# A change to a kernel

A Trainium2 kernel in raw Bass for eight cores. Each change is traced through the code before it is run; then its result is given, and at the end why.

## The inputs

From the reference program:

~~~python
D_MODEL = 1024
BATCH = 8
SEQ = 2048
DEPTH = 4
DEC_BATCH = 128
DEC_SEQ = 8
PAST_LEN = 16384
PAGE_SIZE = 128
D_MIX = D_MODEL
HEAD_DIM = 64
D_A = 3 * D_MIX // 8
D_B = 3 * D_MIX // 8
D_C = D_MIX - D_A - D_B
N_HEADS_B = D_B // HEAD_DIM
CONV_A_WIDTH = 3
CONV_C_WIDTH = 31
CHUNK = 128
D_PLE = 256
D_FF = -(-8 * D_MODEL // (3 * 256)) * 256
D_IN = 3 * D_A + 2 * D_B + 2 * D_C
SPLITS = [D_A, 2 * D_A, 3 * D_A, 3 * D_A + D_B, 3 * D_A + 2 * D_B]
EPS = 1e-6
kernel_name = 'hybrid_shortconv_chunkmlp_conformer_step'
def setup_inputs(seed: int = 0) -> dict:
    key = jax.random.key(seed)
    ks = jax.random.split(key, 32)
    f32 = jnp.float32
    def nrm(k, shape, scale):
        return jax.random.normal(k, shape, f32) * scale
    def gain(k, shape):
        return 1.0 + 0.1 * jax.random.normal(k, shape, f32)
    return {
        'x_prompt': nrm(ks[0], (BATCH, SEQ, D_MODEL), 1.0),
        'x_sample': nrm(ks[1], (DEC_BATCH, DEC_SEQ, D_MODEL), 1.0),
        'state_conv_a': nrm(ks[2], (DEPTH, DEC_BATCH, CONV_A_WIDTH - 1, D_A), 0.5),
        'state_conv_c': nrm(ks[3], (DEPTH, DEC_BATCH, CONV_C_WIDTH - 1, D_C), 0.5),
        'p_prompt': nrm(ks[4], (DEPTH, BATCH, SEQ, D_PLE), 1.0),
        'p_sample': nrm(ks[5], (DEPTH, DEC_BATCH, DEC_SEQ, D_PLE), 1.0),
        'g_mix': gain(ks[6], (DEPTH, D_MODEL)),
        'w_in': nrm(ks[7], (DEPTH, D_MODEL, D_IN), D_MODEL ** -0.5),
        'conv_a_w': nrm(ks[8], (DEPTH, CONV_A_WIDTH, D_A), CONV_A_WIDTH ** -0.5),
        'ln_b_g': gain(ks[9], (DEPTH, D_B)),
        'ln_b_b': nrm(ks[10], (DEPTH, D_B), 0.02),
        'w_s': nrm(ks[11], (DEPTH, N_HEADS_B, CHUNK, CHUNK), CHUNK ** -0.5),
        'b_s': gain(ks[12], (DEPTH, N_HEADS_B, CHUNK)),
        'conv_c_w': nrm(ks[13], (DEPTH, CONV_C_WIDTH, D_C), CONV_C_WIDTH ** -0.5),
        'conv_c_b': nrm(ks[14], (DEPTH, D_C), 0.02),
        'ln_c_g': gain(ks[15], (DEPTH, D_C)),
        'ln_c_b': nrm(ks[16], (DEPTH, D_C), 0.02),
        'g_out_a': gain(ks[17], (DEPTH, D_A)),
        'g_out_b': gain(ks[18], (DEPTH, D_B)),
        'g_out_c': gain(ks[19], (DEPTH, D_C)),
        'w_out': nrm(ks[20], (DEPTH, D_MIX, D_MODEL), D_MIX ** -0.5),
        'g_ffn': gain(ks[21], (DEPTH, D_MODEL)),
        'w_gate': nrm(ks[22], (DEPTH, D_MODEL, D_FF), D_MODEL ** -0.5),
        'w_up': nrm(ks[23], (DEPTH, D_MODEL, D_FF), D_MODEL ** -0.5),
        'w_down': nrm(ks[24], (DEPTH, D_FF, D_MODEL), D_FF ** -0.5),
        'g_ple': gain(ks[25], (DEPTH, D_MODEL)),
        'w_ple_gate': nrm(ks[26], (DEPTH, D_MODEL, D_MODEL), D_MODEL ** -0.5),
        'w_ple_proj': nrm(ks[27], (DEPTH, D_PLE, D_MODEL), D_PLE ** -0.5),
        'g_final': gain(ks[28], (D_MODEL,)),
    }
~~~

## The kernel

This version passes the check below. Parts that the changes do not touch are left out, as marked.

~~~python
import numpy as np
from contextlib import ExitStack
import concourse.bass as bass
import concourse.mybir as mybir
from concourse.bass_utils import run_bass_kernel_spmd
F32 = mybir.dt.float32
BF16 = mybir.dt.bfloat16
FP16 = mybir.dt.float16
ALU = mybir.AluOpType
AF = mybir.ActivationFunctionType
DEPTH = 4
D = 1024
# ... lines 13 to 15 left out
NP = 2
U = 544
HB = 272
TP = 2 * U
NVL = 53
NV = NVL * DEPTH + 8
SBUF_LO = 16512
# ... lines 23 to 83 left out
class Node:
    __slots__ = ("id", "opts", "units", "pre", "nxt", "npre", "lst", "bufs", "port", "table", "nbytes",
                 "eng", "start", "fin", "seq", "est", "peidx", "isdma", "hot", "out", "prio", "val", "vc", "marks", "small", "width", "bank", "tag", "chain")
def dims_of(ap):
    return [(int(s), int(n)) for s, n in ap.ap]
class Graph:
# ... lines 90 to 101 left out
    def cells(self, ap):
        t = ap.tensor
        base = self.bases.get(t.name)
        if base is None:
# ... lines 106 to 127 left out
        for o in offs:
            a = base + (f0 + o) * esz
# ... lines 130 to 182 left out
    def add(self, opts, units, port=False, table=0, nbytes=0, isdma=False, out=False, hot=0.0, small=False, after=()):
# ... lines 184 to 188 left out
        n.port = port
# ... lines 190 to 192 left out
        n.eng = None
# ... lines 194 to 198 left out
        n.small = small
# ... lines 200 to 218 left out
        for p in after:
# ... lines 220 to 233 left out
    def plan(self):
# ... lines 235 to 256 left out
        for n in reversed(nodes):
            d = n.opts[0][1]
            lst = n.start if n.peidx >= 0 else big
            if n.isdma:
                d += DMA_LAT + (1000.0 if n.small else n.nbytes / DMA_RATE + 1500.0)
# ... lines 262 to 388 left out
        while left:
# ... lines 390 to 419 left out
            n.eng = e
# ... lines 421 to 438 left out
            if n.isdma:
                if n.small:
# ... lines 441 to 456 left out
            for m in n.nxt:
                m.npre -= 1
                if m.npre == 0:
                    est = 0.0
                    me = m.opts[0][0]
                    for p, off in m.pre.items():
                        if p.isdma:
                            la = 0.0
                        elif p.eng == "pe":
# ... lines 466 to 468 left out
                        elif p.eng == me:
# ... lines 470 to 477 left out
            for b in n.bufs:
                b.left -= 1
                if b.left == 0:
# ... lines 481 to 483 left out
                    for q in b.nodes:
                        if q.isdma:
                            last[("d", q.id)] = q
                        elif q.eng not in last or last[q.eng].seq < q.seq:
                            last[q.eng] = q
# ... lines 489 to 498 left out
    def link(self, nds):
# ... lines 500 to 509 left out
        def place(n):
            e = n.eng
            kn = clock[e]
            for k, (fn, ops, pre, off) in enumerate(n.units):
# ... lines 514 to 521 left out
                for p, raw in req:
# ... lines 523 to 527 left out
                    else:
                        pe_ = p.eng
# ... lines 530 to 609 left out
def build_program():
# ... lines 611 to 615 left out
    xin = din("xin", [NP, 128, 8, TP])
# ... lines 617 to 623 left out
    wsS = din("wsS", [DEPTH, 32, 6, 32])
# ... lines 625 to 639 left out
    nvp_o = dout("nvp")
    nvs_o = dout("nvs")
    es = ExitStack()
    with es:
        bases = {}
        top = [SBUF_LO]
        def sb_at(name, shape, dt, off):
            t = nc.alloc_sbuf_tensor_at(name, list(shape), dt, offset=off)
            bases[t.name] = off
            n = 1
            for s in shape[1:]:
                n *= s
            assert off + n * (4 if dt == F32 else 2) <= SBUF_HI, (name, off)
            return t
        def sb(name, shape, dt):
# ... lines 655 to 657 left out
            off = top[0]
            top[0] += (n + 31) // 32 * 32
            return sb_at(name, shape, dt, off)
        H = sb("H", [128, 8, TP], F32)
        nb0 = top[0]
        UREG = 7 * 4 * HB * 2
        NF = sb("NF", [128, 2, 7, 4, HB], FP16)
        NFB = sb_at("NFB", [128, 2, 7, 4, HB], BF16, nb0)
        NBH = [sb_at("NBH%d" % u, [128, 8, U], FP16, nb0 + u * UREG) for u in range(2)]
        NBT = [sb_at("NB%d" % u, [128, 8, U], BF16, nb0 + u * UREG) for u in range(2)]
        tail = 8 * U * 2
        GP = sb_at("GP", [128, 16, 180], BF16, nb0 + tail)
        MS = sb_at("MS", [128, 6, 32], BF16, nb0 + tail + 5760)
        G = sb_at("G", [128, 2, 8, 136], BF16, nb0 + UREG + tail)
        PT = sb_at("PT", [128, 2, TP], BF16, nb0 + UREG + tail)
        BS = sb_at("BS", [128, 3, 160], F32, nb0 + UREG + tail + 4352)
        x0 = top[0]
        XB = 7 * 11 * TP * 2
        ACTT = sb("ACTT", [128, 7, 11, 2, HB], FP16)
        ACTB = sb_at("ACTB", [128, 7, 11, 2, HB], BF16, x0)
        o = x0
        XA = []
        for i in range(3):
            XA.append(sb_at("XA%d" % i, [128, 554], FP16, o))
            o += 1120
        DG = sb_at("DG", [128, 9, 128], FP16, o)
        o += 2304
        XG0 = sb_at("XG0", [128, 8, U], FP16, o)
        UB = sb_at("UB", [128, 3 * TP + 32], F32, o)
        o += 13184
        XG1 = sb_at("XG1", [128, 8, U], FP16, o)
        YB = sb_at("YB", [128, 3 * TP + 32], F32, o)
        o += 13184
        VG = sb_at("VG", [128, 4, 384], F32, o)
        YA0 = sb_at("YA0", [128, TP + 32], F32, o)
        o += 6144
        CO = sb_at("CO", [128, 16, 136], F32, o)
        YA1 = sb_at("YA1", [128, 2 * TP + 32], F32, o)
        XG2 = sb_at("XG2", [128, 8, U], FP16, o)
        o += 8704
        VN = sb_at("VN", [128, 10, 384], BF16, o)
        o += 7680
        TZ = sb_at("TZ", [128, 10240], BF16, o)
        YC = sb_at("YC", [128, 2, 8, 136], F32, o)
        XG3 = sb_at("XG3", [128, 8, U], FP16, o + 8704)
        o += 20480
        MP = sb_at("MP", [128, 6, 128], BF16, o)
        o += 1536
        GH = sb_at("GH", [128, 16, 4, 8], BF16, o)
        o += 1024
        BST = sb_at("BST", [128, 10, 8], F32, o)
# ... lines 709 to 715 stand in the diff
        VEC = sb("VEC", [128, NV], F32)
        CARG = sb("CARG", [128, DEPTH, 16, 4], BF16)
        CARA = sb("CARA", [128, DEPTH, 3, 2, 5, 2], F32)
        HA = sb("HA", [128, 3, 2, 4, 2], F32)
        GS = sb("GS", [128, 192], F32)
        ONES = sb("ONES", [128, 128], BF16)
        EPSC = sb("EPSC", [128, 1], F32)
        NEGH = sb("NEGH", [128, 1], F32)
        IDN = sb("IDN", [128, 128], FP16)
        RBS = [sb("RB%d" % i, [128, U], FP16) for i in range(2)]
        TFS = [sb("TF%d" % i, [128, 288], F32) for i in range(6)]
        SQS = [sb("SQ%d" % i, [128, U], BF16) for i in range(4)]
        W2S = []
        while top[0] + 2208 <= SBUF_HI and len(W2S) < 6:
            W2S.append(sb("W%d" % len(W2S), [128, 552], F32))
        PS = es.enter_context(nc.psum_tensor("PS", [128, 8, 512], F32))
        g = Graph(bases)
        psp = g.pool("ps", [PS[:, i, :] for i in range(8)], 2, [PS[:, i:i + 2, :] for i in range(0, 8, 2)])
        rbp = g.pool("rb", [t[:] for t in RBS], 1)
        tfp = g.pool("tf", [t[:] for t in TFS], 3)
        w2p = g.pool("w2", [t[:] for t in W2S], 1)
        sqp = g.pool("sq", [t[:] for t in SQS], 3)
        ringp = [0]
        rviews = {}
        def ring(nbytes, shape, dt, name):
            if ringp[0] + nbytes > RINGB:
                ringp[0] = 0
            off = ringp[0]
            ringp[0] += nbytes
            if dt is None:
                return rview(off, shape, BF16, name + "b"), rview(off, shape, FP16, name + "h")
            return rview(off, shape, dt, name)
        def rview(off, shape, dt, name):
            key = (off, tuple(shape), dt, name)
            if key not in rviews:
                rviews[key] = sb_at("%s_%d" % (name, len(rviews)), [128] + list(shape), dt, ring0 + off)
            return rviews[key]
        def size(ap):
            n = 1
            for s, k in dims_of(ap)[1:]:
                n *= k
            return n
        def vcol(l, off, j=0):
            c = l * NVL + off + j
            return VEC[:, c:c + 1]
        def dma(out, in_, nbytes, eng="sp", isout=False, small=False, hot=0.0, after=()):
            d = {"sp": 550.0, "act": 680.0, "pool": 700.0}[eng]
            return g.add([(eng, d)], [(lambda e, o, i: e.dma_start(out=o, in_=i), [out], [in_], d)],
                         nbytes=nbytes, isdma=True, out=isout, small=small, hot=hot, after=after)
        def mm(items, n_, bank=0):
            units = []
            tot = 0.0
            for (o, lh, rh, st, sp_, w) in items:
                d = max(w / 2.4 + 2.5, 56.0)
                units.append((lambda e, o, a, b, st=st, sp_=sp_: e.matmul(o, a, b, start=st, stop=sp_, skip_group_check=True),
                              [o], [lh, rh], d))
                tot += d
            n = g.add([("pe", tot)], units)
            if items[0][3]:
                n.width = n_
# ... lines 776 to 788 left out
        def copy(out, in_, n, engs=("act", "dve")):
            cost = {"act": 171.0 + 0.832 * n, "dve": 154.0 + 1.04 * n, "pool": 100.0 + 1.2 * n}
            fn = {"act": lambda e, o, i: e.activation(o, i, AF.Copy), "dve": lambda e, o, i: e.tensor_copy(o, i),
                  "pool": lambda e, o, i: e.tensor_copy(o, i)}
            return g.add([(q, cost[q]) for q in engs], [(fn, [out], [in_], 0.0)], port="pool" in engs)
# ... lines 794 to 797 left out
        def tt(out, a, b, op, n, engs=("dve",), fast=False, port=True):
# ... lines 799 to 801 left out
        def stt(out, a, s, b, op0, op1, n, port=True):
# ... lines 803 to 809 left out
        def ts(out, a, s1, s2, op0, op1, n, engs=("dve",)):
# ... lines 811 to 820 left out
        def memset(ap, v, n, eng="pool"):
            return g.add([(eng, 100.0 + 0.6 * n)], [(lambda e, o: e.memset(o, v), [ap], [], 0.0)], port=True)
# ... lines 823 to 825 left out
        def square(out, in_, n, engs=("act",), fast=False):
# ... lines 827 to 840 left out
        both = lambda v: v[:, :, 0:HB]
        BB = (0, 1)
        x0 = [dma(H[:, kc:kc + 2, 0:U], xin[0, :, kc:kc + 2, 0:U], 919142) for kc in range(0, 8, 2)]
        x1 = []
        dma(VEC[:], vec, 128 * NV * 4, eng="act")
        memset(ONES[:], 1.0, 64)
        memset(IDN[:], 1.0, 64)
        for sg_, pat in ((1, [[-1, 128]]), (-1, [[1, 128]])):
            g.add([("pool", 300.0)], [(lambda e, o, i, sg_=sg_, pat=pat: e.affine_select(o, i, pat, ALU.is_ge, 0.0, base=0, channel_multiplier=sg_),
# ... lines 850 to 857 left out
        for kc in range(0, 8, 2):
            x1.append(dma(H[:, kc:kc + 2, U:TP], xin[0, :, kc:kc + 2, U:TP], 919142, after=x0))
        def norm_stats(srcs, inv_n, addlv=2, half=False, sqe=("act", "pool")):
            sqs = []
            b = ps2()
            k = len(srcs)
            left = [k >> addlv if addlv and k % (1 << addlv) == 0 else (k + 1) // 2 if addlv else k]
            tot = left[0]
            def feed(q):
                for h in range(2):
                    mm([(b(bank(h, HB), sub=h), ONES[:], q(lambda v, h=h: v[:, h * HB:(h + 1) * HB]), left[0] == tot, left[0] == 1, HB)], HB, bank=h)
                left[0] -= 1
            for i, s in enumerate(srcs):
                q = Buf(sqp)
                square(q(), s, U, engs=sqe)
                sqs.append((q, 0))
                while len(sqs) >= 2 and sqs[-1][1] == sqs[-2][1] < addlv:
                    b2, kk = sqs.pop()
                    a2, kk = sqs.pop()
                    tt(a2(), a2(), b2(), ALU.add, U, engs=("dve", "pool"), fast=True)
                    sqs.append((a2, kk + 1))
                if sqs[-1][1] == addlv or i == k - 1:
                    feed(sqs.pop()[0])
            assert left[0] == 0 and not sqs
            ln = act(b(both, sub=BB), b(both, sub=BB), AF.Ln, U, scale=inv_n, bias=EPSC[:, 0:1])
            rb = Buf(rbp if half else w2p)
            ln.chain = act(rb(wide2, sub=BB), b(both, sub=BB), AF.Exp, U, scale=-0.5)
            return rb
        def normed(srcs, gcols, dsts, inv_n, addlv=2, split=False, stage=None):
            rb = norm_stats(srcs, inv_n, addlv, stage is not None, sqe=("act", "pool") if stage is not None else MSQ)
            sh = (lambda v: v.rearrange("p (h n) -> p h n", n=HB)) if split else (lambda v: v)
            if stage is not None:
                k0 = len(srcs) - NST
                for s, gc, t in zip(srcs[:k0], gcols, stage):
                    act(t, s, AF.Copy, U, scale=gc)
                for t, d_ in zip(stage[:k0], dsts):
                    tt(d_, sh(t), rb(sh, sub=BB), ALU.mult, U, fast=True)
                for s, gc, d_ in list(zip(srcs, gcols, dsts))[k0:]:
                    stt(d_, sh(s), gc, rb(sh, sub=BB), ALU.mult, ALU.mult, U)
                return
            for s, gc, d_ in zip(srcs, gcols, dsts):
                stt(d_, sh(s), gc, rb(lambda v: sh(v[:, 0:U]), sub=(0, 1)), ALU.mult, ALU.mult, U)
        def norm_nf(u, l):
            g.tag = "nf" + str(u)
            normed([H[:, kc, u * U:(u + 1) * U] for kc in range(8)], [vcol(l, 8, kc) for kc in range(8)],
                   [NFB[:, u, 2 * (kc // 4):2 * (kc // 4) + 2, kc % 4, :] for kc in range(8)], 1.0 / D, addlv=ADDLV, split=True,
                   stage=[(XG3 if u else XG0)[:, kc, :] for kc in range(8)])
            t = NF[:, u]
            x = NFB[:, u]
            n = 4 * HB
            tt(t[:, 4], x[:, 1], x[:, 0], ALU.subtract, n, fast=True)
            tt(t[:, 5], x[:, 3], t[:, 4], ALU.subtract, n, fast=True)
            tt(t[:, 1], x[:, 3], x[:, 1], ALU.subtract, n, fast=True)
            tt(t[:, 6], x[:, 2], t[:, 5], ALU.subtract, n, fast=True)
        def norm_nb(u, src, cols, stage, ks=tuple(range(8))):
# ... lines 913 to 927 stand in the diff
        def wload(src, nfree, shape, dt, name, total=None):
            t = ring(total or nfree * 2, shape, dt, name)
            return t
        def layer(hf, l):
            lastp = hf == NP - 1
            first = hf == 0 and l == 0
            late = x1[3:] if first else ()
            tz_src = wTZ[l]
            wc = []
            for j in range(2):
                t = ring(4096, [8, 256], BF16, "WC")
                dma(t[:], wC[l, j], 1048576, eng="pool", after=x0[1 + 2 * j:2 + 2 * j] if first else ())
                wc.append(t)
            dma(HA[:], sa[l, hf], 24576, small=True, after=late)
            dma(GH[:], sg[l, hf], 262144, eng="pool", hot=20000.0, after=late)
# ... lines 943 to 956 stand in the diff
                copy(GP[:, :, 40:44], CARG[:, l], 64, engs=("pool", "act"))
            act(GP[:, :, 0:40].rearrange("p g (s b) -> p g b s", b=5)[:, :, 0:4, :], GH[:], AF.Copy, 512, scale=2.0)
            taps = VEC[:, l * NVL + 32:l * NVL + 41].unsqueeze(2).to_broadcast([128, 9, 128])
            g.add([("dve", 1360.0), ("pool", 2950.0)], [(lambda e, o, i, x: e.tensor_tensor(o, i.unsqueeze(1).to_broadcast([128, 9, 128]), x, ALU.mult),
                                                        [DG[:]], [IDN[:], taps], 0.0)], port=True)
            rs = ps_()
            items = []
            for hp in range(3):
                for hh in range(2):
                    h = 2 * hp + hh
                    items.append((rs(lambda v, hp=hp, hh=hh: v[hh * 64:(hh + 1) * 64, hp * 160:hp * 160 + 128]),
                                  ONES[:, 0:64], MP[:, h, :], hp == 0, True, 128))
            for hp in range(3):
                for hh in range(2):
                    h = 2 * hp + hh
                    items.append((rs(lambda v, hp=hp, hh=hh: v[hh * 64:(hh + 1) * 64, hp * 160 + 128:hp * 160 + 160]),
                                  ONES[0:32, 0:64], MS[0:32, h, :], False, True, 32))
            def rowsums():
                g.tag = "rowsums"
                mm(items, 480)
                for hp in range(3):
                    stt(BS[:, hp, :], rs(lambda v, hp=hp: v[:, hp * 160:(hp + 1) * 160]), vcol(l, 44, hp), BS[:, hp, :],
                        ALU.mult, ALU.add, 160)
            def c_part(u):
                g.tag = "c_part" + str(u)
                nb = NBT[u]
                for h, (c0, n) in enumerate(((0, 288), (288, 256))):
                    for j in range(2):
                        bg_ = ps_()
                        mm(group(bg_(lambda v, n=n: v[:, 0:n]), [wc[j][:, kc, 128:256] for kc in range(8)],
                                 [nb[:, kc, c0:c0 + n] for kc in range(8)], n), n)
                        bv = ps_()
                        mm(group(bv(lambda v, n=n: v[:, 0:n]), [wc[j][:, kc, 0:128] for kc in range(8)],
                                 [nb[:, kc, c0:c0 + n] for kc in range(8)], n), n)
                        t = Buf(tfp)
                        act(t(lambda v, n=n: v[:, 0:n]), bg_(lambda v, n=n: v[:, 0:n]), AF.Tanh, n, scale=0.5)
                        k0 = u * 64 + h * 32
                        stt(G[:, j, :, k0:k0 + 32], t(lambda v: v[:, 0:256].rearrange("p (t q) -> p q t", q=8)), 1.0,
                            bv(lambda v: v[:, 0:256].rearrange("p (t q) -> p q t", q=8)), ALU.add, ALU.mult, 256, port=False)
                        if h == 0:
                            k1 = (j * 2 + u) * 32
                            stt(GS[:, k1:k1 + 32], t(lambda v: v[:, 256:288]), 1.0, bv(lambda v: v[:, 256:288]), ALU.add, ALU.mult, 32, port=False)
                            copy(G[:, j, :, 128 + u * 4:132 + u * 4].rearrange("p q s -> p s q"),
                                 GS[:, k1:k1 + 32].rearrange("p (s q) -> p s q", q=8), 32, engs=("pool", "act"))
                        elif lastp and u == 1:
                            stt(GS[:, 128 + j * 32:160 + j * 32], t(lambda v: v[:, 224:256]), 1.0, bv(lambda v: v[:, 224:256]), ALU.add, ALU.mult, 32, port=False)
            gin, yin = [], []
            def relay_in():
                g.tag = "relay_in"
                ts(GS[:], GS[:], 0.5, None, ALU.mult, None, 192, engs=("pool",))
                dma(gso[l, hf], GS[:], 98304, isout=True, small=True)
                gin.append([dma(GP[p * 16:(p + 1) * 16, :, 44:180], G[:, :, p, :], 69632, small=True, eng=("sp", "act")[p % 2]) for p in range(8)])
                copy(GP[:, :, 4:40:5], GP[:, :, 172:180], 128, engs=("pool", "act"))
                if not lastp:
                    copy(CARG[:, l], GP[:, :, 168:172], 64, engs=("pool", "act"))
            vw = []
            def v_loads():
                t = ring(6144, [8, 384], BF16, "WV")
                dma(t[:], wV[l], 1572864, eng="pool", after=x1[1:2] if first else ())
                vw.append(t)
            uw = []
            def u_loads():
                t = ring(6144, [8, 384], BF16, "WU")
                dma(t[:], wU[l], 1572864, eng="pool", after=x1[3:4] if first else ())
                uw.append(t)
            def v_part(u):
# ... lines 1023 to 1035 stand in the diff
                        g.add([("dve", 560.0)], [(lambda e, o, i: e.bn_stats(o, i), [BST[0:np_, ti, 0:6]], [vg], 0.0)], port=False)
                        g.add([("dve", 170.0)], [(lambda e, o, i: e.bn_aggr(o, i), [BST[0:np_, ti, 6:8]], [BST[0:np_, ti, 0:6]], 0.0)], port=False)
                    t0 = u * 5 + batch[0]
                    nt = len(batch)
                    vv = BST[0:np_, t0:t0 + nt, 7:8]
                    ts(vv, vv, EPS, None, ALU.add, None, nt, engs=("pool",))
                    g.add([("pool", 560.0)], [(lambda e, o, i, x, nt=nt, np_=np_: e.tensor_tensor(o, i, x.unsqueeze(1).to_broadcast([np_, nt, 1]), ALU.pow),
                                               [vv], [vv, NEGH[0:np_, 0:1]], 0.0)], port=True)
                    for c in batch:
                        ti = u * 5 + c
                        vg = VG[0:np_, ti % 4, :]
                        isout = c == 4 or (lastp and u == 1 and c == 3)
                        if not isout:
                            ts(VN[0:np_, ti, :], vg, BST[0:np_, ti, 6:7], BST[0:np_, ti, 7:8], ALU.subtract, ALU.mult, 384)
                        else:
                            ts(vg, vg, BST[0:np_, ti, 6:7], BST[0:np_, ti, 7:8], ALU.subtract, ALU.mult, 384)
# ... lines 1052 to 1058 stand in the diff
                wu = uw[0]
                for hp in range(3):
                    b = ps2()
                    for h in range(2):
                        mm(group(b(bank(h, HB), sub=h), [wu[:, kc, hp * 128:(hp + 1) * 128] for kc in range(8)],
                                 [nb[:, kc, h * HB:(h + 1) * HB] for kc in range(8)], HB), HB, bank=h)
                    act(UB[:, hp * TP + u * U:hp * TP + (u + 1) * U].rearrange("p (h n) -> p h n", n=HB), b(both, sub=BB), AF.Gelu, U)
            def conv31():
                g.tag = "conv31"
                for (g0, n) in ((0, 3), (3, 3), (6, 3), (9, 3), (12, 2), (14, 2)):
                    b = ps_()
                    its = []
                    for i in range(n):
                        gr = g0 + i
                        for t in range(5):
                            its.append((b(lambda v, i=i: v[:, i * 168:(i + 1) * 168]), TZ[:, (gr * 5 + t) * 128:(gr * 5 + t + 1) * 128],
                                        GP[:, gr, t:t + 168], i == 0 and t == 0, t == 4, 168))
                    mm(its, 168 * n)
                    half(CO[:, g0:g0 + n, 0:128], b(lambda v, n=n: v[:, 0:n * 168].rearrange("p (g t) -> p g t", t=168)[:, :, 40:168]), 128 * n)
                    half(CO[:, g0:g0 + n, 128:136], b(lambda v, n=n: v[:, 0:n * 168].rearrange("p (g t) -> p g t", t=168)[:, :, 0:40:5]), 8 * n)
                for q in range(8):
                    yin.append(dma(YC[:, :, q, :], CO[q * 16:(q + 1) * 16, :, :], 139264, small=True, eng=("sp", "act")[q % 2]))
            def lnc_block(hb):
                g.tag = "lnc_block" + str(hb)
                q0 = hb * 4
                yc = [YC[:, j, q0:q0 + 4, :].rearrange("p q t -> p (q t)") for j in range(2)]
                cps, sqs = [], []
                for j in range(2):
                    c_ = Buf(sqp)
                    biased(c_(), yc[j], vcol(l, 47, j), U)
                    cps.append(c_)
                def total(qs):
                    b = ps2()
                    for h in range(2):
                        mm(group(b(bank(h, HB), sub=h), [ONES[:], ONES[:]], [q(lambda v, h=h: v[:, h * HB:(h + 1) * HB]) for q in qs], HB), HB, bank=h)
                    return b
                bm = total(cps)
                for j in range(2):
                    s_ = Buf(sqp)
                    square(s_(), cps[j](), U, engs=("act", "dve"), fast=True)
                    sqs.append(s_)
                bq = total(sqs)
                mb, vb = Buf(w2p), Buf(w2p)
                act(mb(wide2, sub=BB), bm(both, sub=BB), AF.Copy, U, scale=1.0 / 256)
                act(vb(wide2, sub=BB), bm(both, sub=BB), AF.Square, U, scale=1.0 / 256)
                stt(vb(wide2, sub=BB), bq(both, sub=BB), 1.0 / 256, vb(wide2, sub=BB), ALU.mult, ALU.subtract, U, port=False)
                ln = act(vb(wide, sub=(0, 1)), vb(wide, sub=(0, 1)), AF.Ln, U, bias=EPSC[:, 0:1])
                ln.chain = act(vb(wide, sub=(0, 1)), vb(wide, sub=(0, 1)), AF.Exp, U, scale=-0.5)
                for j in range(2):
                    stt(yc[j], yc[j], vcol(l, 47, j), mb(wide, sub=(0, 1)), ALU.add, ALU.subtract, U)
                    tt(yc[j], yc[j], vb(wide, sub=(0, 1)), ALU.mult, U, engs=("dve", "pool"))
                    act(yc[j], yc[j], AF.Silu, U, scale=vcol(l, 49, j), bias=vcol(l, 51, j))
# ... lines 1111 to 1117 left out
            def yc_out(u):
                g.tag = "yc_out" + str(u)
                for j in range(2):
                    for h in range(2):
                        o = NBT[u][:, 6 + j, h * 288:h * 288 + 256].rearrange("p (t q) -> p t q", q=8)
                        k0 = u * 64 + h * 32
                        copy(o, YC[:, j, :, k0:k0 + 32].rearrange("p q t -> p t q"), 256, engs=YOE)
                    o = NBT[u][:, 6 + j, 256:288].rearrange("p (s q) -> p s q", q=8)
                    copy(o, YC[:, j, :, 128 + u * 4:132 + u * 4].rearrange("p q s -> p s q"), 32, engs=YOE)
            aw = []
            def a_loads(j):
                t = ring(6144, [8, 384], BF16, "WA")
                dma(t[:], wA[l, j], 1572864, eng="pool", after=late or (gin[0][6:8] if RLA and gin else ()))
                aw.append(t)
            def a_part(u, j):
                g.tag = "a_part" + str(u)
                nb = NBT[u]
                w = aw[j]
                xa = XA[(u * 3 + j) % 3]
                smp = lambda o: xa[:, o:o + 40].rearrange("p (s k) -> p s k", k=10)
                copy(smp(514)[:, :, 0:2], HA[:, j, u], 8, engs=("pool",) if hf == 1 and l == 0 else ("pool", "act"))
                if hf == 0 and u == 0:
                    memset(xa[:, 0:2], 0.0, 2)
                else:
                    copy(xa[:, 0:2], CARA[:, l, j, 1 - u, 0, :], 2, engs=("pool",) if hf == 1 and l == 0 else ("pool", "act"))
                blocks = ((0, 288), (288, 256))
                def proj(c):
                    b = ps2()
                    for h, (c0, n) in enumerate(blocks):
                        mm(group(b(bank(h, n), sub=h), [w[:, kc, c:c + 128] for kc in range(8)], [nb[:, kc, c0:c0 + n] for kc in range(8)], n), n, bank=h)
                    return b
                pr = lambda v: v[:, :, 0:256]
                ps8 = lambda v: v[:, 0, 256:288].rearrange("p (s q) -> p s q", q=8)
                bc = proj(128)
                t = Buf(w2p)
                copy(t(lambda v: v[:, 0:512].rearrange("p (h n) -> p h n", h=2), sub=0), bc(pr, sub=BB), 512, engs=("act",))
                copy(t(lambda v: v[:, 512:544], sub=1), bc(lambda v: v[:, 0, 256:288]), 32, engs=("act",))
                bx = proj(0)
                tt(xa[:, 2:514].rearrange("p (h n) -> p h n", h=2), bx(pr, sub=BB), t(lambda v: v[:, 0:512].rearrange("p (h n) -> p h n", h=2), sub=0),
                   ALU.mult, 512, port=False)
                tt(smp(514)[:, :, 2:10], bx(ps8), t(lambda v: v[:, 512:544].rearrange("p (s q) -> p s q", q=8), sub=1), ALU.mult, 32, port=False)
                last2 = xa[:, 504:554].rearrange("p (s k) -> p s k", k=10)[:, :, 8:10]
                copy(CARA[:, l, j, u], last2, 10, engs=("pool", "act"))
                bb = proj(256)
                bs_ = Buf(w2p)
                copy(bs_(lambda v: v[:, 0:512].rearrange("p (h n) -> p h n", h=2), sub=0), bb(pr, sub=BB), 512)
                copy(bs_(lambda v: v[:, 512:544], sub=1), bb(lambda v: v[:, 0, 256:288]), 32)
                cv = ps2()
                mm([(cv(lambda v: v[:, 0, 0:512], sub=0), DG[:, 3 * k + j, :], xa[:, k:k + 512], k == 0, k == 2, 512) for k in range(3)], 512)
                mm([(cv(lambda v: v[:, 1, 0:32].rearrange("p (s q) -> p s q", q=8), sub=1), DG[:, 3 * k + j, :], smp(514)[:, :, k:k + 8], k == 0, k == 2, 32) for k in range(3)], 32, bank=1)
                ya, yo = (YA0, u * U) if j == 0 else (YA1, (j - 1) * TP + u * U)
                tt(two(ya, yo), cv(lambda v: v[:, 0, 0:512].rearrange("p (h n) -> p h n", h=2), sub=0),
                   bs_(lambda v: v[:, 0:512].rearrange("p (h n) -> p h n", h=2), sub=0), ALU.mult, 512, port=False)
                tt(ya[:, yo + 256:yo + 288], cv(lambda v: v[:, 1, 0:32], sub=1), bs_(lambda v: v[:, 512:544], sub=1), ALU.mult, 32, port=False)
            def two(v, o):
                return v[:, o:o + 576].rearrange("p (h x) -> p h x", h=2)[:, :, 0:256]
            def mixing(u):
# ... lines 1175 to 1186 stand in the diff
                    its = []
                    for c in range(4):
                        for hh in range(2):
                            h = 2 * hp + hh
                            its.append((b(lambda v, c=c, hh=hh: v[hh * 64:(hh + 1) * 64, c * 128:(c + 1) * 128]),
                                        VN[:, u * 5 + c, h * 64:(h + 1) * 64], MP[:, h, :], c == 0, True, 128))
                    mm(its, 512)
                    tmp = Buf(w2p)
                    stt(tmp(lambda v: v[:, 0:512].rearrange("p (c t) -> p c t", c=4), sub=0), b(lambda v: v.rearrange("p (c t) -> p c t", c=4)),
                        vcol(l, 41, hp), BS[:, hp, 0:128].unsqueeze(1).to_broadcast([128, 4, 128]), ALU.mult, ALU.add, 512, port=False)
                    stt(tmp(lambda v: v[:, 512:544], sub=1), pz(lambda v, hp=hp: v[:, hp * 32:(hp + 1) * 32]), vcol(l, 41, hp),
                        BS[:, hp, 128:160], ALU.mult, ALU.add, 32, port=False)
                    yo = hp * TP + u * U
                    tt(two(YB, yo), tmp(lambda v: v[:, 0:512].rearrange("p (h t) -> p h t", h=2), sub=0), two(UB, yo), ALU.mult, 512, engs=("dve", "pool"))
                    tt(YB[:, yo + 256:yo + 288], tmp(lambda v: v[:, 512:544], sub=1), UB[:, yo + 256:yo + 288], ALU.mult, 32, engs=("dve", "pool"))
            def b_norm(u):
                g.tag = "b_norm" + str(u)
                normed([YB[:, hp * TP + u * U:hp * TP + (u + 1) * U] for hp in range(3)], [vcol(l, 27, hp) for hp in range(3)],
                       [NBT[u][:, 3 + hp, :] for hp in range(3)], 1.0 / 384, addlv=1)
            def a_norm(u):
                g.tag = "a_norm" + str(u)
                srcs = [YA0[:, u * U:(u + 1) * U]] + [YA1[:, j * TP + u * U:j * TP + (u + 1) * U] for j in range(2)]
                normed(srcs, [vcol(l, 24, j) for j in range(3)], [NBT[u][:, j, :] for j in range(3)], 1.0 / 384, addlv=1)
            ow = []
            def o_loads(i):
                t = ring(4096, [8, 256], BF16, "WO")
                dma(t[:], wO[l, i], 1048576, eng="pool", after=yin[6:8] if RLO else ())
                ow.append(t)
# ... lines 1215 to 1234 stand in the diff
            mixing(0)
            a_part(0, 0)
            lnc_block(0)
            lnc_block(1)
            a_part(0, 1)
            a_part(0, 2)
            b_norm(0)
            yc_norm(0)
            yc_norm(1)
            yc_out(0)
            a_part(1, 0)
            a_norm(0)
            mixing(1)
            a_part(1, 1)
            a_part(1, 2)
            b_norm(1)
            o_loads(0)
            o_loads(1)
            dma(nao[l, hf], CARA[:, l].rearrange("p a b c d -> p (a b c d)"), 30720, isout=True, small=True)
            yc_out(1)
            a_norm(1)
            o_loads(2)
            o_loads(3)
            for u in range(2):
                g.tag = "wout" + str(u)
                for m in range(8):
                    w = ow[m // 2]
                    b = ps2()
                    for h in range(2):
                        mm(group(b(bank(h, HB), sub=h), [w[:, kc, (m % 2) * 128:(m % 2 + 1) * 128] for kc in range(8)],
                                 [NBT[u][:, kc, h * HB:(h + 1) * HB] for kc in range(8)], HB), HB, bank=h)
                    hh = H[:, m, u * U:(u + 1) * U].rearrange("p (h n) -> p h n", n=HB)
                    tt(hh, hh, b(both, sub=BB), ALU.add, U, port=False)
                norm_nf(u, l)
            if hf == 0:
                dma(sco[l], sold[l], 360448, isout=True)
            units = []
            def gu_slab(s):
                g.tag = "gusum"
                tb, th = ring(7168, [7, 4, 128], None, "WG")
                dma(tb[:, 0:4], wGU[l, s], 1048576, eng="pool")
                b = tb[:].rearrange("p a b c -> p a (b c)")
                f = th[:].rearrange("p a b c -> p a (b c)")
                tt(f[:, 4], b[:, 2], b[:, 3], ALU.add, 512, fast=True, engs=("dve", "pool"))
                tt(f[:, 5], f[:, 4], b[:, 0], ALU.subtract, 512, fast=True, engs=("dve", "pool"))
                tt(f[:, 2], b[:, 0], b[:, 2], ALU.subtract, 512, fast=True, engs=("dve", "pool"))
                tt(f[:, 6], b[:, 1], f[:, 5], ALU.subtract, 512, fast=True, engs=("dve", "pool"))
                return [(tb if q in (0, 1, 3) else th)[:, q] for q in range(7)]
            def gu_unit(s, u, w):
                g.tag = "gu"
                i = s // 2
# ... lines 1286 to 1290 left out
                def p1():
# ... lines 1292 to 1294 left out
                    copy(st["f"](col), st["a"](col), HB, engs=("act",))
# ... lines 1296 to 1298 left out
                def p6():
                    prod(st["a"](col), 5, 5, False)
                    st["s"] = Buf(tfp)
                    copy(st["s"](col), st["a"](col), HB, engs=("act", "dve"))
# ... lines 1303 to 1306 left out
                def p7():
                    prod(st["a"](col), 2, 1, False)
                    st["t"] = Buf(tfp)
                    copy(st["t"](col), st["a"](col), HB, engs=("act", "dve"))
# ... lines 1311 to 1327 left out
            def d_load(mp):
                g.tag = "dsum"
                w = {}
                for q, src in ((0, 0), (2, 2), (3, 3), (1, 1)):
                    w[q] = ring(2816, [11, 128], None, "WD")
                    dma(w[q][0][:], wD[l, mp, src], 720896, eng="pool")
# ... lines 1334 to 1344 left out
            def d_unit(mp, u, w):
# ... lines 1346 to 1349 left out
                def hb(row, h):
                    return H[:, mp + 4 * row, u * U + h * HB:u * U + (h + 1) * HB]
                def hadd(row, h, b):
                    tt(hb(row, h), hb(row, h), b(col), ALU.add, HB, port=False)
                def p1():
# ... lines 1355 to 1357 left out
                    copy(st["f"](col), st["a"](col), HB, engs=("act",))
# ... lines 1359 to 1411 left out
            dma(PT[:], pin[l, hf], 1114112, eng="pool")
            def ple_norm(u):
                norm_nb(u, H, [vcol(l, 16, kc) for kc in range(8)], NBH[u], (0, 4, 1, 5, 2, 6, 3, 7))
# ... lines 1415 to 1425 left out
            dma(wpp[:], wPP[l], 1048576, eng="pool")
            wpg = []
            for i in range(4):
                t = ring(4096, [8, 256], BF16, "WO")
                dma(t[:], wPG[l, i], 1048576, eng="pool")
                wpg.append(t)
            last = l == DEPTH - 1
            if last and hf == 0:
                for u in range(2):
                    for kc in range(0, 8, 2):
                        dma(XST[:, kc:kc + 2, u * U:(u + 1) * U], xin[1, :, kc:kc + 2, u * U:(u + 1) * U], 919142)
            def tail_ple(wpp, wpg):
                for h in range(2):
                    c0 = U + h * HB
                    for m in range(0, 8, 2):
# ... lines 1441 to 1451 left out
                        hh = H[:, m:m + 2, c0:c0 + HB]
                        tt(hh, hh, t(wide2, sub=BB), ALU.add, U, engs=("dve",))
                    b = ps_()
                    for m in range(0, 8, 2):
                        q = Buf(sqp)
                        square(q(lambda v: v.rearrange("p (h n) -> p h n", n=HB)), H[:, m:m + 2, c0:c0 + HB], U, engs=("act", "pool"))
# ... lines 1458 to 1461 left out
                    for kc in range(8):
                        hs = H[:, kc, c0:c0 + HB]
# ... lines 1464 to 1470 left out
                        dma(y_o[hf, :, kc:kc + 1, c0:c0 + HB], H[:, kc:kc + 1, c0:c0 + HB], 139264, eng=("sp", "act")[kc % 2], isout=True, small=True)
            for u in range(2):
# ... lines 1473 to 1476 left out
                for m in range(8):
# ... lines 1478 to 1489 left out
                    hh = H[:, m, u * U:(u + 1) * U]
                    tt(hh, hh, t(wide, sub=BB), ALU.add, U, engs=("dve", "pool"))
                if not last:
                    norm_nb(u, H, [vcol(l + 1, 0, kc) for kc in range(8)], (XG0, XG1)[u])
                else:
                    if hf == 0:
                        norm_nb(u, XST, [vcol(0, 0, kc) for kc in range(8)], XG2)
                    if hf == 1:
                        fnorm(1, u)
        for u in range(2):
            norm_nb(u, H, [vcol(0, 0, kc) for kc in range(8)], (XG0, XG1)[u])
        for hf in range(NP):
            for l in range(DEPTH):
                layer(hf, l)
# ... lines 1504 to 1556 left out
def _host_layout(inp):
# ... lines 1558 to 1579 left out
    wsS = np.zeros((DEPTH, 4, 8, 6, 4, 8), f)
    sub = ws[:, :, :8, :8].transpose(0, 3, 1, 2)
    for s in range(4):
        wsS[:, s, :, :, s, :] = sub
    wsS = wsS.reshape(DEPTH, 32, 6, 32)
# ... lines 1585 to 1613 left out
    shared = {"vec": vec, "lnb": lnb, "wsP": wsP, "wsS": wsS, "bsc": bsc,
# ... lines 1615 to 1620 left out
    for c in range(NCORE):
        b0 = c * 16
        xa = np.concatenate([inp["x_prompt"][c], inp["x_sample"][b0:b0 + 16].reshape(128, D)], axis=0)
        xin = np.stack([xa[tok[p]].T.reshape(8, 128, TP).transpose(1, 0, 2) for p in range(NP)])
# ... lines 1625 to 1632 left out
        for k, v in (("xin", xin), ("pin", pin), ("sa", sa), ("sg", sg), ("sold", so)):
# ... lines 1634 to 1643 left out
    R = res.results
# ... lines 1645 to 1663 left out
~~~

## The check

Each version is built for the chip and then run in the instruction-level simulator with its race detector on. The run must end, and the outputs must be finite and agree with the reference within bounds. A version can fail by a data race, a semaphore race, a deadlock, NaN or inf, wrong values, a read of memory that it has not written, or a refusal by the build. The simulator fills memory that was never written with NaN and refuses most reads of bytes that still belong to an earlier tile.

## Change 1, to the kernel above

~~~diff
--- before.py
+++ after.py
@@ -709,7 +709,9 @@
         o += 320
         LNB = sb_at("LNB", [128, 2, 384], F32, o)
         o += 3072
-        assert o <= x0 + XB, (o - x0, XB)
+        ST = sb_at("ST", [128, 8, 64], BF16, o)
+        o += 1024
+        assert o <= top[0], (o - x0, XB)
         XST = sb_at("XST", [128, 8, TP], F32, x0)
         ring0 = top[0]
         top[0] += RINGB
@@ -913,15 +915,18 @@
             g.tag = "nb" + str(u)
             normed([src[:, kc, u * U:(u + 1) * U] for kc in ks], [cols[kc] for kc in ks], [NBT[u][:, kc, :] for kc in ks], 1.0 / D,
                    addlv=ADDLV, stage=[stage[:, kc, :] for kc in ks])
-        def fnorm(p, u, after=()):
+        def fnorm(p, u):
             g.tag = "fnorm" + str(u)
             hs = [H[:, kc, u * U:(u + 1) * U] for kc in range(8)]
             normed(hs, [VEC[:, DEPTH * NVL + kc:DEPTH * NVL + kc + 1] for kc in range(8)], hs, 1.0 / D)
+            if p:
+                yload(p, u)
+        def yload(p, u, after=()):
             for kc in range(0, 8, 2):
                 dma(y_o[p, :, kc:kc + 2, u * U:(u + 1) * U], H[:, kc:kc + 2, u * U:(u + 1) * U], 919142, isout=True, after=after)
-        def xload(u):
+        def xload(u, after=()):
             for kc in range(0, 8, 2):
-                dma(H[:, kc:kc + 2, u * U:(u + 1) * U], xin[1, :, kc:kc + 2, u * U:(u + 1) * U], 919142)
+                dma(H[:, kc:kc + 2, u * U:(u + 1) * U], xin[1, :, kc:kc + 2, u * U:(u + 1) * U], 919142, after=after)
         def group(o, lhs, rhs, w, st0=True):
             k = len(lhs)
             return [(o, lhs[i], rhs[i], st0 and i == 0, i == k - 1, w) for i in range(k)]
@@ -943,14 +948,16 @@
             for i in range(4):
                 dma(TZ[:, i * 2560:(i + 1) * 2560], tz_src[:, i * 2560:(i + 1) * 2560], 1310720, eng="pool", after=late)
             dma(MP[:], wsP[l], 393216, eng="pool", after=late)
-            dma(MS[0:32], wsS[l], 24576, eng="pool", small=True, after=late)
+            for r in (0, 32):
+                dma(MS[r:r + 32], wsS[l], 24576, eng="pool", small=True, after=late)
             dma(BS[:], bsc[l], 245760, small=True, after=late)
             dma(LNB[:], lnb[l], 393216, small=True, after=late)
             g.add([("pool", 1900.0)], [(lambda e, o, i: e.affine_select(o, i, [[0, 6], [1, 128]], ALU.is_ge, 0.0,
                                                                        base=0, channel_multiplier=-1), [MP[:]], [MP[:]], 0.0)], port=True)
-            g.add([("pool", 500.0)], [(lambda e, o, i: e.affine_select(o, i, [[0, 6], [1, 32]], ALU.is_ge, 0.0,
-                                                                      base=0, channel_multiplier=-1),
-                                      [MS[0:32]], [MS[0:32]], 0.0)], port=True)
+            for n_, b_ in ((64, 32), (32, 0)):
+                g.add([("pool", 500.0)], [(lambda e, o, i, b_=b_: e.affine_select(o, i, [[0, 6], [1, 32]], ALU.is_ge, 0.0,
+                                                                                 base=b_, channel_multiplier=-1),
+                                          [MS[0:n_]], [MS[0:n_]], 0.0)], port=True)
             if hf == 0:
                 memset(GP[:, :, 40:44], 0.0, 64)
             else:
@@ -1023,13 +1030,14 @@
                 g.tag = "v_part" + str(u)
                 nb = NBT[u]
                 wv = vw[0]
-                for batch in ((0, 1), (2, 3), (4,)):
+                copy(ST[:, :, u * 32:(u + 1) * 32], nb[:, :, 256:288], 256, engs=("act", "dve", "pool"))
+                for batch in ((0, 1), (2, 3), (4,))[:2 + u]:
                     for c in batch:
                         ti = u * 5 + c
-                        np_ = 128 if c < 4 else 32
+                        np_ = 128 if c < 4 else 64
                         b = ps_()
                         v0 = (0, 128, 288, 416, 256)[c]
-                        lh = [nb[:, kc, v0:v0 + np_] for kc in range(8)]
+                        lh = [nb[:, kc, v0:v0 + np_] if c < 4 else ST[:, kc, :] for kc in range(8)]
                         mm([(b(lambda v, np_=np_: v[0:np_, 0:384]), lh[kc], wv[:, kc, :], kc == 0, kc == 7, 384) for kc in range(8)], 384 if c < 4 else 0)
                         vg = VG[0:np_, ti % 4, :]
                         act(vg, b(lambda v, np_=np_: v[0:np_, 0:384]), AF.Gelu, 384)
@@ -1052,7 +1060,7 @@
                             copy(VN[0:np_, ti, :], vg, 384, engs=("act", "pool"))
                             tt(vg, vg, LNB[0:np_, 0, :], ALU.mult, 384, engs=("pool",))
                             tt(vg, vg, LNB[0:np_, 1, :], ALU.add, 384, engs=("pool",))
-                            dma(nvs_o[l, hf * 2 + u] if c == 4 else nvp_o[l], vg, np_ * 1536, isout=True, small=True)
+                            dma(nvs_o[l, hf * 2:hf * 2 + 2].rearrange("s p d -> (s p) d") if c == 4 else nvp_o[l], vg, np_ * 1536, isout=True, small=True)
             def u_part(u):
                 g.tag = "u_part" + str(u)
                 nb = NBT[u]
@@ -1175,12 +1183,11 @@
                 g.tag = "mixing" + str(u)
                 pz = ps_()
                 its = []
-                ti = u * 5 + 4
                 for hp in range(3):
                     for hh in range(2):
                         h = 2 * hp + hh
                         its.append((pz(lambda v, hp=hp, hh=hh: v[hh * 64:(hh + 1) * 64, hp * 32:(hp + 1) * 32]),
-                                    VN[0:32, ti, h * 64:(h + 1) * 64], MS[0:32, h, :], hp == 0, True, 32))
+                                    VN[u * 32:(u + 1) * 32, 9, h * 64:(h + 1) * 64], MS[u * 32:(u + 1) * 32, h, :], hp == 0, True, 32))
                 mm(its, 96)
                 for hp in range(3):
                     b = ps_()
@@ -1215,20 +1222,23 @@
             c_part(0)
             v_loads()
             v_part(0)
+            if hf == 1 and l == 0:
+                fnorm(0, 0)
+                yload(0, 0)
             u_loads()
             c_part(1)
             relay_in()
             u_part(0)
             if hf == 1 and l == 0:
-                fnorm(0, 0, gin[0][7:8])
-                xload(0)
+                xload(0, gin[0][7:8])
+                fnorm(0, 1)
             a_loads(0)
             rowsums()
             v_part(1)
             a_loads(1)
             conv31()
             if hf == 1 and l == 0:
-                fnorm(0, 1, yin[7:8])
+                yload(0, 1, yin[7:8])
                 xload(1)
             u_part(1)
             a_loads(2)
~~~

### Trace

1. The diff, hunk by hunk.
- Hunk 709: new tile `ST` [128, 8, 64] BF16, 1024 bytes, after `LNB` in the overlay at `x0`; the assert limit moves from `x0 + XB` to `top[0]`.
- Hunk 913: `fnorm` loses its stores, which move to the new `yload` (called inside `fnorm` only `if p`); `xload` gains `after`. Touches `H`, `y_o`, `xin`.
- Hunk 943: `MS` is loaded on partitions 0:32 and 32:64; two `affine_select` calls over `MS[0:64]` (base 32) and `MS[0:32]` (base 0).
- Hunk 1023: sample columns `nb[:, :, 256:288]` are copied to `ST`; batch `(4,)` runs only for u = 1, with `np_` = 64 and `ST` as lhsT. Touches `VG`, `BST`, `VN`, pool "ps".
- Hunk 1052: one DMA stores both halves to `nvs_o[l, hf*2:hf*2+2]`.
- Hunk 1175: the `pz` matmuls read `VN[u*32:(u+1)*32, 9]` and `MS[u*32:(u+1)*32]`.
- Hunk 1215: `fnorm`, `yload`, `xload` are reordered at hf = 1, l = 0.

2. Does `ST` fit? Offsets from `x0`: XA 3 × 1120 = 3360; DG to 5664; UB to 18848; YB to 32032; VG to 38176; CO to 46880; VN to 54560; TZ to 75040; MP to 76576; GH to 77600; BST to 77920; LNB to 80992; ST to 82016. `ACTT` is 7 × 11 × 2 × 272 × 2 = 83776 bytes, a multiple of 32, so `top[0]` = `x0` + 83776. `XB` = 7 × 11 × 1088 × 2 = 167552 disagrees with that: it uses `TP` = 4 × HB where `ACTT` has 2 × HB, so the old assert was loose by a factor of two and the new one is the true bound. 82016 ≤ 83776 holds, 1760 bytes spare, and `ring0` does not move.

3. What else owns bytes 80992 to 82016? `XST` covers 8 × 1088 × 4 = 34816 bytes and ends far below. `ACTT`/`ACTB` cover them, as they cover `LNB` and `BST`. `sb_at` records `bases[t.name] = off`, and `cells` forms `base + (f0 + o) * esz`, so accesses are keyed by address, and the `ST` copy is listed through `g.add` with `[out], [in_]`. The edge-building lines are left out. Within a layer `ST` is written under its own name before it is read: `v_part(0)` writes columns 0:32, `v_part(1)` writes 32:64, and only then batch `(4,)` reads `ST[:, kc, :]`. The FFN writes `ACTT` later in program order.

4. The `ST` copy. Output [128, 8, 32], input [128, 8, 32], both BF16 in SBUF, 256 elements: legal on act, dve or pool. Is `NBT[0]` still the normed input then? `v_part(0)` comes before `b_norm(0)`, `yc_out(0)` and `a_norm(0)`, the writers of `NBT[0]`; `v_part(1)` likewise precedes `b_norm(1)`.

5. The mask on `MS`. `MS` is declared [128, 6, 32] at `nb0 + tail + 5760` = 14464, ending at 14848 < `UREG` = 15232, so partitions 32:64 are its own bytes, and the second DMA writes them. With `channel_multiplier=-1` and pattern `[[0, 6], [1, 32]]` the kept condition is base − p + j ≥ 0. First call, base 32: p = 0 gives 32 + j, kept; p = 31 gives 1 + j, kept; p = 32 keeps j ≥ 0; p = 48 keeps j ≥ 16; p = 63 keeps j = 31. Second call, base 0 on 0:32: j ≥ p, the old mask. Both halves end equal, and both selects start at partition 0. `b_` is bound as a default argument.

6. Pool neighbours of those selects. The Trainium skill, GPSIMD Engine Reference, warns that consecutive Pool instructions do not order the eight cores, each serving its own 16 partitions. The second select reads partitions 0:32 that cores 0 and 1 wrote themselves, and both nodes list `MS[0:n_]` as output and input, so the graph sees the overlap. `rowsums` reads only `MS[0:32]`, whose content is unchanged.

7. `v_part` by hand. u = 0: `[:2]` gives (0,1), (2,3); ti 0..3, VG slots 0..3, `isout` false. u = 1: `[:3]`; ti 5, 6 use slots 1, 2; ti 7, 8 use slots 3, 0; ti 9 uses slot 1 with `np_` = 64. The matmul has lhsT [128, 64], rhs [128, 384], output `v[0:64, 0:384]`, inside one bank, start at kc = 0. Rows 0:32 are the u = 0 samples, rows 32:64 the u = 1 samples. `BST[0:64, 9]`, `NEGH[0:64]`, `LNB[0:64]`, `VN[0:64, 9]` all lie in 128-partition tiles; `LNB[:]` is loaded whole; the `NEGH` memset is left out, but batches with `np_` = 128 read `NEGH[0:128]`. `VN[:, 4]` and `BST[:, 4]` are now unwritten; the c loop of `mixing` reads `u*5 + c` for c < 4 only, and the `ti` line is removed with its single use.

8. The `nvs_o` store. `(s p) d` with s = 2 and, from the old per-index store of `VG[0:32]`, p = 32 gives 64 rows of 384. Row s × 32 + p is index `hf*2 + s`, matching step 7. The slice is on the DRAM side and contiguous. hf = 0 covers 0:2, hf = 1 covers 2:4.

9. `mixing`. `v_part(1)` is traced before `mixing(0)`, so `VN[0:32, 9]` is written. For u = 1 both operands start at partition 32; the Trainium skill, TensorE: Matmul & The Clock Gate, allows a row tile at 0/32/64/96 taken from the operands' start partition. Is there a bank conflict across row tiles? The Trainium skill, PSUM — Partial Sum Buffer, forbids different row tiles writing one bank at once. All six items of one `pz` share the row position u × 32; the next matmuls go to a fresh `b = ps_()`. Flags: hp = 0 starts with hh = 0 (quadrants 0, 1) and hh = 1 (quadrants 2, 3); hp = 1, 2 overwrite disjoint columns 32:64, 64:96. An earlier occupant of the `pz` bank was released after its DVE or ACT read, which followed its matmuls.

10. The order at hf = 1, l = 0. Half 0: `fnorm(0, 0)` scales `H[:, :, 0:U]` in place, `yload(0, 0)` stores it, `xload(0, ...)` overwrites it. Half 1: `fnorm(0, 1)`, then `yload(0, 1, ...)`, then `xload(1)`. Each half is normed once, stored once, reloaded before `wout`. `c_part`, `v_part`, `u_part` read `NBT`, not `H`; `NBT` came from `XST`. `fnorm` takes pool buffers ("ps", "sq", "w2") and frees them itself; no other buffer is held open across the new positions.

11. The `after` edges. `gin[0]` exists once `relay_in()` ran, `yin[7:8]` once `conv31()` ran; both point backwards in program order, so no cycle forms. The dropped `after` on the half-0 store ordered it behind a `GP` DMA that shares no bytes with it. `fnorm(1, u)` has p = 1 and still stores; the printed call passes two arguments. `tail_ple` stores on its own; its call site is left out.

12. Weighing. Space, masks, first writes, row order and the reordered stores all close. The riskiest new access is the `pz` matmul on `VN[32:64, 9]` with `MS[32:64]`, closed by `copy(VN[0:np_, ti, :], vg, ...)` at `np_` = 64 and by `for r in (0, 32)` with the base-32 select. What remains is the new schedule from the unprinted planner. The version is expected to pass.

Verdict before the run: it passes the check (chance of passing: 82 in 100).

### Result

The version passed the check. It also gave the right result on a Trainium2 chip.

## Why change 1 passed

A near version failed with a data race:

~~~text
RaceCondition: Serialization hazard (Pool instruction with Q7 core 2 reading SBUF partitions 32-47 then Pool instruction with Q7 core 0 reading SBUF partitions 32-47): the earlier instruction is Pool instruction #48 and engine Pool is only synchronized with Pool instructions through #46 when the current instruction issues; two Q7 cores both reading, or both writing, the same 16 SBUF partitions at the same time can corrupt data and hang the Pool engine (seen on trn2 hardware). Make the Pool engine wait for the earlier instruction's completion before it issues the current one.
Earlier instruction:
[cut]
~~~

From that version to this one:

~~~diff
--- before.py
+++ after.py
@@ -955,8 +955,8 @@
             g.add([("pool", 1900.0)], [(lambda e, o, i: e.affine_select(o, i, [[0, 6], [1, 128]], ALU.is_ge, 0.0,
                                                                        base=0, channel_multiplier=-1), [MP[:]], [MP[:]], 0.0)], port=True)
-            for r in (0, 32):
-                g.add([("pool", 500.0)], [(lambda e, o, i: e.affine_select(o, i, [[0, 6], [1, 32]], ALU.is_ge, 0.0,
-                                                                          base=0, channel_multiplier=-1),
-                                          [MS[r:r + 32]], [MS[r:r + 32]], 0.0)], port=True)
+            for n_, b_ in ((64, 32), (32, 0)):
+                g.add([("pool", 500.0)], [(lambda e, o, i, b_=b_: e.affine_select(o, i, [[0, 6], [1, 32]], ALU.is_ge, 0.0,
+                                                                                 base=b_, channel_multiplier=-1),
+                                          [MS[0:n_]], [MS[0:n_]], 0.0)], port=True)
             if hf == 0:
                 memset(GP[:, :, 40:44], 0.0, 64)
~~~

The fragile place is the mask on the new half `MS[32:64]`. The near version ran one `affine_select` per half, on `MS[r:r + 32]`. The Q7 cores of a Pool compute instruction are counted from the operand's start partition, so on `MS[32:64]` core 0 serves partitions 32-47. The message gives the rule: two Q7 cores reading, or writing, the same 16 partitions at once can corrupt data and hang Pool. It names core 2, then core 0, both reading partitions 32-47, with Pool synchronized only through #46 while the earlier instruction is #48. The later one fits the select on `MS[32:64]`. The earlier one starts at partition 0 and spans at least 48 partitions; the pair is cut, and it is likely the `MP[:]` select traced just before the two `MS` selects. `MP` and `MS` share no bytes, so likely no address edge ordered them.

`for n_, b_ in ((64, 32), (32, 0))` with `MS[0:n_]` starts both selects at partition 0, so core k stays on partitions 16k to 16k+15, as in the `MP[:]` select and as in the passing kernel's single `MS[0:32]` select. `base=b_` keeps the values right: base 32 keeps all of rows 0:32 and j ≥ p − 32 on rows 32:64; base 0 then masks rows 0:32. The chip run gave the right result.

The trace in hindsight. Step 5 decided it, noting that "both selects start at partition 0" and checking both masks; it did not say that the start partition fixes the core map. Step 6 tested only shared bytes and missed the hazard between instructions that share partitions but no bytes. Steps 3 and 6 rested on left-out edge-building lines, step 7 on the left-out `NEGH` write, step 8 on an inferred `nvs_o` shape, step 9 on the left-out pool release, step 10 on the left-out code that decides when `rs = ps_()`, named before both `fnorm` calls and first written in `rowsums()`, takes its bank, step 11 on the unseen `tail_ple` call. The pass settles those, the planner doubt of step 12 for this schedule, and the matmul operands at partition 32.

To carry over. When a change adds a Pool compute instruction whose operand starts at a partition other than 0, count the Q7 cores from that start and compare with the neighbouring Pool instructions: two different cores both reading, or both writing, the same 16 partitions need a completion wait or an explicit drain between the two instructions, even where the two tiles share no bytes.
